# A change to a kernel

A Trainium2 kernel in raw Bass. Each change is traced through the code before it is run; then its result is given, and at the end why.

## The inputs

From the reference program:

~~~python
D_MODEL = 2048
BATCH = 1
SEQ = 512
DEPTH = 1
DEC_BATCH = 8
DEC_SEQ = 4
PAST_LEN = 2048
PAGE_SIZE = 128
D_MIX = D_MODEL
N_GROUPS = 4
D_GROUP = D_MIX // N_GROUPS
HEAD_DIM = 64
N_HEADS_FOX = D_GROUP // HEAD_DIM
N_HEADS_SB = D_GROUP // HEAD_DIM
POOL_WINDOWS = (2, 4, 8, 16)
POOL_MAX = max(POOL_WINDOWS)
POOL_CH = D_GROUP // len(POOL_WINDOWS)
CONV_W = 4
LRU_BLOCKS = 8
LRU_BLOCK_DIM = D_GROUP // LRU_BLOCKS
LRU_C = 8.0
D_FF = 4 * D_MODEL
D_IN = 9 * D_GROUP + N_HEADS_FOX
QBLOCK = 128
FORGET_BIAS = 2.0
EPS = 1e-6
kernel_name = 'hybrid_pool_rglru_fox_stickbreak_step'
~~~

The reference program's inputs, by name, type and shape:

~~~text
x_prompt: float32 [1, 512, 2048]
x_sample: float32 [8, 4, 2048]
cache_fox_kv: float32 [1, 160, 128, 2, 8, 64]
cache_fox_logf: float32 [1, 160, 128, 8]
cache_sb_kv: float32 [1, 160, 128, 2, 8, 64]
state_pool: float32 [1, 8, 15, 512]
state_conv: float32 [1, 8, 3, 512]
state_lru: float32 [1, 8, 512]
page_table: int32 [8, 16]
norm1_g: float32 [1, 2048]
w_in: float32 [1, 2048, 4616]
pool_w: float32 [1, 4, 128, 128]
pool_scale: float32 [1, 512]
conv_w: float32 [1, 4, 512]
conv_b: float32 [1, 512]
lru_wa: float32 [1, 8, 64, 64]
lru_ba: float32 [1, 512]
lru_wx: float32 [1, 8, 64, 64]
lru_bx: float32 [1, 512]
lru_lambda: float32 [1, 512]
fox_bf: float32 [1, 8]
fox_q_g: float32 [1, 64]
fox_k_g: float32 [1, 64]
out_g: float32 [1, 2048]
w_out: float32 [1, 2048, 2048]
norm2_g: float32 [1, 2048]
w_up: float32 [1, 2048, 8192]
w_down: float32 [1, 8192, 2048]
~~~

## The kernel

This version passes the check below. Parts that the changes do not touch are left out, as marked.

~~~python
from contextlib import ExitStack
import numpy as np
import concourse.bass as bass
from concourse import mybir
F32 = mybir.dt.float32
F32R = mybir.dt.float32r
I32 = mybir.dt.int32
ALU = mybir.AluOpType
ACT = mybir.ActivationFunctionType
AX_X = mybir.AxisListType.X
P = 128
D_MODEL, D_GROUP, D_FF = 2048, 512, 8192
SEQ, DEC_BATCH, DEC_SEQ = 512, 8, 4
NEW = DEC_BATCH * DEC_SEQ
TOK = SEQ + NEW
HALF = TOK // 2
PAGE, PAST = 128, 2048
PAGES = PAST // PAGE
POOL_PAGES = 160
HEADS, HEAD_DIM = 8, 64
PAIRS = HEADS // 2
KEYS = PAST + NEW
KT = D_MODEL // P
GT = D_GROUP // P
ROWS = 32
POOL_MAX, CONV_W = 16, 4
LRU_C = 8.0
EPS = 1e-6
MASKED = -1.0e30
CHUNK = 2048
IN_GROUPS, OUT_GROUPS, FF_CHUNKS = 9, 4, 16
C_IN = 1
C_OUT = C_IN + 4 * IN_GROUPS
C_MLP = C_OUT + 4 * OUT_GROUPS
CHUNKS = C_MLP + 8 * FF_CHUNKS
U_POOL, X_LRU, G_LRU, FQ, FK, FV, SQ, SK, SV = range(9)
Y_POOL, Y_LRU, Y_SB, Y_FOX = U_POOL, X_LRU, G_LRU, FQ
_W = [("norm1", 16), ("norm2", 16), ("out_g", 16), ("pool_scale", 4), ("conv_w", 16), ("conv_b", 4),
# ... lines 39 to 43 left out
N_PARAM = _at
_K = [("ident", P), ("ones", P), ("same_head", P), ("fox_mask", P), ("sb_mask", P),
# ... lines 46 to 50 left out
N_CONST = _at
def build_step(nc, xT, weights, params, consts, neg_head, neg_seq, pool_w, lru_w, state_pool,
# ... lines 53 to 55 left out
    BASE = 16512
    A_CONST = BASE
    A_RAW = A_CONST + 8192
    A_PROJ = A_RAW + 6 * CHUNK * 4
    SLOT = GT * TOK * 4
    A_ACT = A_PROJ + IN_GROUPS * SLOT
    A_END = 229344
    A_KEEP = A_END - 29824
    def at(name, shape, dt, offset):
        return nc.alloc_sbuf_tensor_at(name, shape, dt, offset=offset)
    class Region:
        def __init__(self, start, end):
            self.next, self.end = start, end
        def take(self, name, shape, dt=F32):
            size = int(np.prod(shape[1:])) * 4
            t = at(name, shape, dt, self.next)
            self.next += (size + 31) // 32 * 32
            assert self.next <= self.end, (name, self.next, self.end)
            return t
# ... lines 75 to 82 left out
    w_raw = [r.take(f"w_raw{i}", [P, CHUNK]) for i in range(2)]
    w_hi = [r.take(f"w_hi{i}", [P, CHUNK], F32R) for i in range(2)]
    w_lo = [r.take(f"w_lo{i}", [P, CHUNK], F32R) for i in range(2)]
    proj = at("proj", [P, IN_GROUPS, GT, TOK], F32, A_PROJ)
    act_hi = at("act_hi", [P, KT, TOK], F32R, A_ACT)
    act_lo = at("act_lo", [P, KT, TOK], F32R, A_ACT + KT * TOK * 4)
    x_in = at("x_in", [P, KT, TOK], F32, A_PROJ + 5 * SLOT)
    r = Region(A_PROJ, A_PROJ + SLOT)
    n1_tmp = [r.take(f"n1_tmp{i}", [P, TOK]) for i in range(4)]
    r = Region(A_KEEP, A_END)
    q_pad = [r.take(f"q_pad{x}", [P, DEC_BATCH, PAIRS, ROWS]) for x in range(2)]
    v_new = [r.take(f"v_new{x}", [NEW, D_GROUP]) for x in range(2)]
    k_new = [r.take(f"k_new{x}", [P, PAIRS, NEW]) for x in range(2)]
    log_decay = r.take("log_decay", [DEC_BATCH * HEADS, KEYS])
    neg_seq_sb = r.take("neg_seq_sb", [DEC_BATCH * HEADS, DEC_BATCH * P])
    neg_head_sb = r.take("neg_head_sb", [HEADS, HEADS * P])
    r = Region(A_ACT, A_KEEP)
    lx = r.take("lx", [P, GT, TOK])
    lr = r.take("lr", [P, GT, TOK])
# ... lines 102 to 110 left out
    seq_h = r.take("seq_h", [P, GT, DEC_BATCH, DEC_SEQ + 1])
    r = Region(A_KEEP, A_END)
    pool_w_sb = r.take("pool_w_sb", [P, GT, P])
    lru_w_sb = r.take("lru_w_sb", [P, 2, GT, P])
# ... lines 115 to 119 left out
    pool_d = [r.take(f"pool_d{i}", [P, TOK]) for i in range(2)]
    r = Region(A_ACT, A_KEEP)
    v_tok = [r.take(f"v_tok{x}", [P, GT, D_GROUP]) for x in range(2)]
    pf = [r.take(f"pf{i}", [P, SEQ]) for i in range(3)]
    ps = [r.take(f"ps{i}", [P, SEQ]) for i in range(2)]
    pa = [r.take(f"pa{i}", [P, SEQ]) for i in range(2)]
    pc = [r.take(f"pc{i}", [P, SEQ]) for i in range(2)]
    ptf = [r.take(f"ptf{i}", [P, SEQ]) for i in range(2)]
    pts = [r.take(f"pts{i}", [P, SEQ]) for i in range(2)]
    stat = r.take("stat", [P, 3, 4])
    c_prompt = r.take("c_prompt", [HEADS, SEQ])
    r = Region(A_PROJ + G_LRU * SLOT, A_PROJ + (G_LRU + 1) * SLOT)
    sq_tmp = [r.take(f"sq_tmp{i}", [P, TOK]) for i in range(2)]
    rs_tmp = [r.take(f"rs_tmp{i}", [P, TOK]) for i in range(2)]
    r = Region(A_PROJ + 4 * SLOT, A_KEEP)
    k_ring = r.take("k_ring", [P, 2, 4, PAIRS, PAGE])
    v_ring = r.take("v_ring", [P, PAGES, D_GROUP])
    s_fox = r.take("s_fox", [P, KEYS])
    s_z = r.take("s_z", [P, KEYS])
    s_l = r.take("s_l", [P, KEYS])
    s_r = r.take("s_r", [P, KEYS])
    p_t = r.take("p_t", [P, 2, 4, P])
    o_sb = r.take("o_sb", [P, P])
    q_now = [r.take(f"q_now{x}", [P, PAIRS, ROWS]) for x in range(2)]
    neg_now = r.take("neg_now", [DEC_BATCH * HEADS, P])
    dstat = r.take("dstat", [P, 4])
    hid_hi = at("hid_hi", [P, 2, GT, TOK], F32R, A_PROJ)
    hid_lo = at("hid_lo", [P, 2, GT, TOK], F32R, A_PROJ + 2 * SLOT)
    x_res = at("x_res", [P, KT, TOK], F32, A_PROJ + 4 * SLOT)
    r = Region(A_PROJ + 8 * SLOT, A_ACT)
    n2_tmp = [r.take(f"n2_tmp{i}", [P, TOK]) for i in range(4)]
    bank = ctx.enter_context(nc.psum_tensor("bank", [P, 8, 512], F32))
    def pair_of(n):
        q = n % 4
        return bank[:, 2 * q:2 * q + 2, 0:HALF]
    def cc(name, a=0, n=1):
        return const[:, CONST[name] + a:CONST[name] + a + n]
    ident, ones, same_head = cc("ident", 0, P), cc("ones", 0, P), cc("same_head", 0, P)
    def pcol(name, k=0):
        return par[:, PARAM[name] + k:PARAM[name] + k + 1]
    D_NBA, D_NBX, D_SPL, D_FQ = 0, 4, 8, 12
    D_LE = 16
    def sem(name):
        return ctx.enter_context(nc.semaphore(name))
# ... lines 164 to 215 left out
    outs = sem("outs")
    f_score, s_score = sem("f_score"), sem("s_score")
    f_max = sem("f_max")
    f_exp = sem("f_exp")
    f_prob, s_prob = sem("f_prob"), sem("s_prob")
    s_ln = sem("s_ln")
    s_diff = sem("s_diff")
    f_pt, s_pt = sem("f_pt"), sem("s_pt")
    f_ptsb, s_ptsb = sem("f_ptsb"), sem("s_ptsb")
    f_av, s_av = sem("f_av"), sem("s_av")
    f_y, s_y = sem("f_y"), sem("s_y")
    q_staged, s_staged = sem("q_staged"), sem("s_staged")
    k_loaded = [sem(f"k_loaded{i}") for i in range(2)]
    v_loaded = [sem(f"v_loaded{i}") for i in range(4)]
    ld_ready = sem("ld_ready")
    d_rinv = sem("d_rinv")
    d_sp = sem("d_sp")
    d_sum = sem("d_sum")
    d_score = sem("d_score")
    d_copied = sem("d_copied")
    d_max = sem("d_max")
    d_exp = sem("d_exp")
    d_ln = sem("d_ln")
    d_diff = sem("d_diff")
    d_wgt = sem("d_wgt")
    d_pt = sem("d_pt")
    d_ptsb = sem("d_ptsb")
    d_av = sem("d_av")
    d_o = sem("d_o")
    d_ot = sem("d_ot")
    d_y = sem("d_y")
    xr_in = sem("xr_in")
    sq_in = sem("sq_in")
    hid_h = sem("hid_h")
    hid_l = sem("hid_l")
    n_outs = [0]
    class Own:
        def __init__(self, eng, s):
            self.eng, self.s, self.n = eng, s, 0
        def then(self, ins):
            ins.then_inc(self.s, 1)
            self.n += 1
            return self.n
        def wait(self, n=None):
            self.eng.wait_ge(self.s, self.n if n is None else n)
    ENGINES = 5
    def end_stage(eng, n):
        eng.sem_inc(stage_end, 1)
        eng.wait_ge(stage_end, ENGINES * n)
    def load_chunk(sp, c0, i=0, step=0):
        if not (c0 < 2 and step == 0):
            sp.wait_ge(w_low, c0 - 1 + step * i)
        sp.dma_start(w_raw[c0 % 2][:], weights[bass.ds(c0 + step * i, 1)].rearrange("a p n -> (a p) n")
                     ).then_inc(w_loaded[c0 % 2], 16)
    def high_part(act, c0, i=0, step=0):
        act.wait_ge(w_loaded[c0 % 2], 16 * (c0 // 2 + 1) + 8 * step * i)
        if not (c0 < 2 and step == 0):
            act.wait_ge(strips, 4 * (c0 - 1) + 4 * step * i)
        nc.scalar.activation(w_hi[c0 % 2][:], w_raw[c0 % 2][:], ACT.Copy).then_inc(w_high, 1)
    def low_part(dve, c0, i=0, step=0):
        dve.wait_ge(w_high, c0 + 1 + step * i)
        nc.vector.tensor_tensor(w_lo[c0 % 2][:], w_raw[c0 % 2][:], w_hi[c0 % 2][:].bitcast(F32),
                                ALU.subtract).then_inc(w_low, 1)
    def multiply(pe, c0, rhs_hi, rhs_lo, first, last, i=0, step=0, tile0=None, split=None):
        if split:
            pe.wait_ge(a_low, split)
        pe.wait_ge(w_low, c0 + 1 + step * i)
        hi = w_hi[c0 % 2][:].rearrange("p (k n) -> p k n", k=4)
        lo = w_lo[c0 % 2][:].rearrange("p (k n) -> p k n", k=4)
        for m in range(4):
            n, per = tile0
# ... lines 287 to 291 left out
            for k in range(4):
                cols = slice(m * P, m * P + P)
                begin, end = first and k == 0, last and k == 3
                for h in range(2):
                    t = slice(h * HALF, h * HALF + HALF)
# ... lines 297 to 304 left out
    def square_tiles(act, src, t0, tiles, tmp, k0, ready):
        for t in tiles:
            k = k0 + t
            ready(act, t)
            if t >= t0 + 2:
                act.wait_ge(summed, k - 1)
            elif t0 > 0:
                act.wait_ge(a_low, k - 1)
            nc.scalar.activation(tmp[t % 2][:], src(t), ACT.Square).then_inc(squares, 1)
    def norm_act(act, own, src, jobs, tmp, k0, j0, ready, between=None, squared=False):
        for j, (t0, n) in enumerate(jobs):
            if not squared:
                square_tiles(act, src, t0, range(t0, t0 + n), tmp, k0, ready)
            if between:
                between()
            act.wait_ge(sums_out, j0 + j + 1)
            if t0 > 0:
                act.wait_ge(normed, k0 + t0)
            rs = tmp[3][:].rearrange("p (h t) -> p h t", h=2)
            nc.scalar.activation(rs, bank[:, 0:2, 0:HALF], ACT.Ln, scale=1.0 / (n * P), bias=EPS
                                 ).then_inc(own.s, 1)
            own.n += 1
            own.wait()
            nc.scalar.activation(rs, rs, ACT.Exp, scale=-0.5).then_inc(rstd, 1)
            for t in range(t0, t0 + n):
                act.wait_ge(normed, k0 + t + 1)
                nc.scalar.activation(act_hi[:, t], tmp[t % 2][:], ACT.Copy).then_inc(a_high, 1)
    def sum_tiles(dve, t0, tiles, tmp, k0):
        for t in tiles:
            dve.wait_ge(squares, k0 + t + 1)
            if t == t0:
                nc.vector.tensor_copy(tmp[2][:], tmp[t % 2][:]).then_inc(summed, 1)
            else:
                dve.wait_ge(summed, k0 + t)
                nc.vector.tensor_tensor(tmp[2][:], tmp[2][:], tmp[t % 2][:], ALU.add).then_inc(summed, 1)
    def norm_dve(dve, src, gain, jobs, tmp, k0, j0, between=None, summed_up=False):
        for j, (t0, n) in enumerate(jobs):
            if not summed_up:
                if j > 0:
                    dve.wait_ge(sums_out, j0 + j)
                sum_tiles(dve, t0, range(t0, t0 + n), tmp, k0)
            if between:
                between()
            dve.wait_ge(rstd, j0 + j + 1)
            dve.wait_ge(summed, k0 + t0 + n)
            def low(t):
                dve.wait_ge(a_high, k0 + t + 1)
                nc.vector.tensor_tensor(act_lo[:, t], tmp[t % 2][:], act_hi[:, t].bitcast(F32),
                                        ALU.subtract).then_inc(a_low, 1)
            for t in range(t0, t0 + n):
                if t >= t0 + 2:
                    dve.wait_ge(a_low, k0 + t - 1)
                nc.vector.scalar_tensor_tensor(out=tmp[t % 2][:], in0=src(t), scalar=gain(t), in1=tmp[3][:],
                                               op0=ALU.mult, op1=ALU.mult).then_inc(normed, 1)
                if t > t0:
                    low(t - 1)
            low(t0 + n - 1)
            dve.wait_ge(a_low, k0 + t0 + n)
    def norm_pe(pe, jobs, tmp, k0, j0):
        for j, (t0, n) in enumerate(jobs):
            pe.wait_ge(summed, k0 + t0 + n)
            if j0 + j > 0:
                pe.wait_ge(rstd, j0 + j)
            for h in range(2):
                ins = nc.tensor.matmul(bank[:, h, 0:HALF], ones, tmp[2][:, h * HALF:h * HALF + HALF],
                                       start=True, stop=True)
            ins.then_inc(sums_out, 1)
    NORM1 = [(0, KT)]
    NORMY = [(GT * g, GT) for g in range(4)]
    NORM2 = [(0, KT)]
    y_slot = [Y_POOL, Y_LRU, Y_FOX, Y_SB]
    def y_src(t):
        return proj[:, y_slot[t // GT], t % GT]
    T_OUT = 1 + 4 * IN_GROUPS
    T_MLP = T_OUT + 4 * OUT_GROUPS
    T_LAST = T_MLP + 20 * FF_CHUNKS - 16
    UNITS = 4 * HEADS
    block = ctx.enter_context(nc.Block())
    @block.sync
    def _(sp):
# ... lines 385 to 389 left out
        load_chunk(sp, 1)
        with sp.Fori(0, (C_OUT - 1) // 2) as i:
            load_chunk(sp, 2, i, 2)
            load_chunk(sp, 3, i, 2)
        load_chunk(sp, C_OUT + 1)
        end_stage(sp, 1)
        sp.dma_start(pool_w_sb[:], pool_w).then_inc(small_in, 16)
# ... lines 397 to 423 left out
        for b in range(DEC_BATCH):
            sp.dma_start(log_decay[HEADS * b:HEADS * b + HEADS, PAST + DEC_SEQ * b:PAST + DEC_SEQ * b + DEC_SEQ],
                         logit[:, SEQ + DEC_SEQ * b:SEQ + DEC_SEQ * b + DEC_SEQ]).then_inc(table_in, 16)
        sp.wait_ge(outs, 16 * n_outs[0])
        sp.wait_ge(table_in, 16 * 8)
        end_stage(sp, 3)
        sp.dma_start(ids[:], page_ids).then_inc(table_in, 16)
        sp.wait_ge(table_in, 16 * 9)
        def load_keys(b, x, cache, first):
            for blk in range(4):
                for j in range(4):
                    page = sp.value_load(ids[0:1, bass.ds(PAGES * b + 4 * blk + j, 1)], min_val=0, max_val=POOL_PAGES - 1)
                    if j == 0 and not (first and blk < 2):
                        sp.wait_ge(d_score, 10 * b + 5 * x + (blk - 1 if blk >= 2 else blk - 2))
                    sp.dma_start(k_ring[:, blk % 2, j].rearrange("p h k -> p (h k)"),
                                 cache[bass.ds(page, 1)].rearrange("a p n -> (a p) n")).then_inc(k_loaded[blk % 2], 16)
        load_keys(0, 0, fox_k, True)
        load_keys(0, 1, sb_k, False)
        with sp.Fori(1, DEC_BATCH) as b:
            load_keys(b, 0, fox_k, False)
            load_keys(b, 1, sb_k, False)
        end_stage(sp, 4)
        for q in range(4):
            sp.dma_start(x_res[:, 4 * q:4 * q + 4], xT[:, 4 * q:4 * q + 4]).then_inc(xr_in, 16)
        with sp.Fori(0, (CHUNKS - C_OUT - 2) // 2) as i:
            load_chunk(sp, C_OUT + 2, i, 2)
            load_chunk(sp, C_OUT + 3, i, 2)
        if (CHUNKS - C_OUT) % 2:
            load_chunk(sp, CHUNKS - 1)
        for q in range(4):
            sp.wait_ge(evac_b, 4 + T_LAST + 4 * (q + 1))
            sp.dma_start(y_out[:, 4 * q:4 * q + 4], x_res[:, 4 * q:4 * q + 4]).then_inc(outs, 16)
            n_outs[0] += 1
        sp.wait_ge(outs, 16 * n_outs[0])
    @block.gpsimd
    def _(pool):
        own = Own(pool, pool_own)
        pool.wait_ge(consts_in, 32)
        end_stage(pool, 1)
        PRE = POOL_MAX - 1
        own.then(nc.gpsimd.memset(psum_a[:, 0:POOL_MAX], 0.0))
        own.then(nc.gpsimd.memset(psum_b[:, 0:POOL_MAX], 0.0))
        pool.wait_ge(small_in, 16 * 5)
        nc.gpsimd.tensor_copy(ext_pool[:, :, :, PRE:],
                              proj[:, U_POOL, :, SEQ:].rearrange("p g (b t) -> p g b t", b=DEC_BATCH)
                              ).then_inc(ext_ready, 1)
        for g in range(GT):
            w = 2 ** (g + 1)
            u = proj[:, U_POOL, g]
            if g >= 2:
                pool.wait_ge(gate_mm, 8 + g - 1)
            d = pool_d[g % 2]
            own.wait()
            own.then(nc.gpsimd.tensor_copy(psum_a[:, POOL_MAX:], u[:, 0:SEQ]))
            own.wait()
            pool.wait_ge(ext_ready, 2)
            own.then(nc.gpsimd.tensor_copy(pseq_a[:], ext_pool[:, g]))
            a, b, sa, sb_ = psum_a, psum_b, pseq_a, pseq_b
# ... lines 482 to 497 left out
            own.wait()
            nc.gpsimd.tensor_tensor(d[:], d[:], u, ALU.subtract).then_inc(pool_diff, 1)
        pool.wait_ge(pool_diff, GT)
        end_stage(pool, 2)
        own.then(nc.gpsimd.memset(log_decay[:, PAST:], 0.0))
        for x in range(2):
            own.then(nc.gpsimd.memset(q_pad[x][:], 0.0))
        own.wait()
        pool.sem_inc(q_cleared, 1)
        pool.dma_start(idx[:], page_rows).then_inc(lf_gather, 16)
        pool.wait_ge(lf_gather, 16)
        own.then(nc.gpsimd.tensor_scalar(idx[:], idx[:], float(HEADS), par[0:DEC_BATCH * HEADS, PARAM["head_row"]:PARAM["head_row"] + 1],
                                         ALU.mult, ALU.add))
        own.wait()
        for j in range(PAGES):
            nc.gpsimd.indirect_dma_start(log_decay[:, PAGE * j:PAGE * j + PAGE], None, logf_cache,
                                         bass.IndirectOffsetOnAxis(ap=idx[:, j:j + 1], axis=0)).then_inc(lf_gather, 16)
        pool.wait_ge(lf_gather, 16 * (PAGES + 1))
        pool.sem_inc(lf_rows, 1)
        end_stage(pool, 3)
        def load_values(b, x, cache, first):
            for blk in range(4):
                for j in range(4):
                    page = pool.value_load(ids[0:1, bass.ds(PAGES * b + 4 * blk + j, 1)], min_val=0, max_val=POOL_PAGES - 1)
                    if j == 0 and not first:
                        pool.wait_ge(d_av, 10 * b + 5 * x + blk - 4)
                    pool.dma_start(v_ring[:, 4 * blk + j], cache[bass.ds(page, 1)].rearrange("a p n -> (a p) n")
                                 ).then_inc(v_loaded[blk], 16)
        def stage(b, first):
            if not first:
                pool.wait_ge(d_score, 10 * b - 5)
            nc.gpsimd.tensor_copy(q_now[0][:], q_pad[0][:, bass.ds(b, 1)].rearrange("p a h r -> p (a h) r")
                                  ).then_inc(q_staged, 1)
            nc.gpsimd.tensor_copy(neg_now[:], neg_seq_sb[:, bass.ds(b * P, P)]).then_inc(q_staged, 1)
            if not first:
                load_values(b - 1, 1, sb_v, False)
                pool.wait_ge(d_score, 10 * b)
            nc.gpsimd.tensor_copy(q_now[1][:], q_pad[1][:, bass.ds(b, 1)].rearrange("p a h r -> p (a h) r")
                                  ).then_inc(s_staged, 1)
            load_values(b, 0, fox_v, first)
        pool.wait_ge(table_in, 16 * 9)
        stage(0, True)
        with pool.Fori(1, DEC_BATCH) as b:
            stage(b, False)
        load_values(DEC_BATCH - 1, 1, sb_v, False)
        end_stage(pool, 4)
    @block.scalar
    def _(act):
        own = Own(act, act_own)
        def f(out, in_, func, **kw):
            return nc.scalar.activation(out, in_, func, **kw)
        act.sem_inc(evac_a, 4)
        act.wait_ge(consts_in, 32)
        def first_parts():
            high_part(act, 0)
            high_part(act, 1)
        norm_act(act, own, lambda t: x_in[:, t], NORM1, n1_tmp, 0, 0,
                 lambda e, t: e.wait_ge(x_loaded[t // 4], 16), first_parts)
        act.wait_ge(strips, 4)
        f(logit[:, 0:HALF], bank[0:HEADS, 0, 0:HALF], ACT.Copy).then_inc(evac_a, 1)
        high_part(act, 2)
        with act.Fori(0, IN_GROUPS) as g:
            for j in range(4):
                if j == 3:
                    for m in range(4):
                        act.wait_ge(strips, 4 * (C_IN + 3) + m + 1 + 16 * g)
                        f(proj[:, bass.ds(g, 1), m, 0:HALF].rearrange("p a t -> p (a t)"), pair_of(1 + m)[:, 0], ACT.Copy
                          ).then_inc(evac_a, 1)
                high_part(act, C_IN + j + 2, g, 4)
        act.wait_ge(evac_a, 4 + T_OUT)
        act.wait_ge(w_high, C_OUT + 2)
        end_stage(act, 1)
        e1 = derived[:, 16:20]
# ... lines 571 to 588 left out
        f(lm[:], lm[:], ACT.Sqrt).then_inc(mult_ready, 1)
        act.wait_ge(gelu_arg, 1)
        f(li[:], proj[:, G_LRU], ACT.Square).then_inc(gelu_in, 1)
        act.wait_ge(gelu_arg, 2)
        f(li[:], li[:], ACT.Tanh, scale=0.7978845608028654).then_inc(gelu_tanh, 1)
        act.wait_ge(src_out, 32)
        for g in range(GT):
            act.wait_ge(gate_mm, 8 + g + 1)
            f(proj[:, Y_POOL, g].rearrange("p (h t) -> p h t", h=2), pair_of(g), ACT.Copy,
              scale=pcol("pool_scale", g)).then_inc(gate_read, 1)
        act.wait_ge(gate_read, 12)
        end_stage(act, 2)
        lf_e = rs_tmp[0][0:HEADS]
        own.then(f(lf_e, logit[:], ACT.Abs, bias=par[0:HEADS, PARAM["fox_b"]:PARAM["fox_b"] + 1]))
        own.wait()
        own.then(f(lf_e, lf_e, ACT.Exp, scale=-1.0))
        own.wait()
        f(lf_e, lf_e, ACT.Ln, bias=1.0).then_inc(lf_ln, 1)
        act.wait_ge(new_lf, 1)
        def v_store(n):
            act.wait_ge(v_turned, n + 1)
            x, tt = divmod(n, 5)
            if tt < 4:
                f(v_tok[x][:, tt], bank[:, 4 + n % 4], ACT.Copy).then_inc(v_stored, 1)
            else:
                f(v_new[x][:], bank[0:NEW, 4 + n % 4], ACT.Copy).then_inc(v_stored, 1)
        for t in range(8):
            src = proj[:, (FQ, FK)[t // 4], t % 4]
            if t >= 2:
                act.wait_ge(head_sum, t - 1)
            f(sq_tmp[t % 2][:], src, ACT.Square).then_inc(head_sq, 1)
            v_store(t)
            act.wait_ge(head_sum, t + 1)
            if t >= 2:
                act.wait_ge(head_norm, t - 1)
            rs = rs_tmp[t % 2][:].rearrange("p (h t) -> p h t", h=2)
            own.then(f(rs, bank[:, 2 * (t % 2):2 * (t % 2) + 2, 0:HALF], ACT.Ln, scale=1.0 / HEAD_DIM, bias=EPS))
            own.wait()
            f(rs, rs, ACT.Exp, scale=-0.5).then_inc(head_rs, 1)
        v_store(8)
        v_store(9)
        nc.scalar.preload_act_table_set("natural_log_exp_and_others")
        for i in range(UNITS + 4):
            if i < UNITS:
                n = (i % 4 + 1) * P
                act.wait_ge(f_max, i + 1)
                if i >= 3:
                    act.wait_ge(f_pt, i - 2)
                f(pf[i % 3][:, 0:n], bank[:, i % 2, 0:n], ACT.Exp, bias=stat[:, i % 3, 0:1],
                  accum_out=stat[:, i % 3, 1:2]).then_inc(f_exp, 1)
                act.wait_ge(s_score, i + 1)
                if i >= 2:
                    act.wait_ge(s_prob, i - 1)
                a = pa[i % 2][:, 0:n]
# ... lines 643 to 654 left out
            if i >= 4:
# ... lines 656 to 658 left out
                act.wait_ge(s_av, k + 1)
                f(proj[o:o + HEAD_DIM, Y_SB, h // 2, P * q:P * q + P], bank[o:o + HEAD_DIM, 7, 0:P], ACT.Copy
                  ).then_inc(s_y, 1)
        act.wait_ge(s_y, UNITS)
        end_stage(act, 3)
        def fox_exp(b):
            act.wait_ge(d_max, b + 1)
            f(s_fox[:], s_fox[:], ACT.Exp, bias=dstat[:, 0:1], accum_out=dstat[:, 1:2]).then_inc(d_exp, 1)
        def sb_logs(b, base, per, first=False):
            act.wait_ge(d_copied, 10 * b + 10)
            s = act_own
            f(s_l[:], s_z[:], ACT.Abs).then_inc(s, 1)
            turn_store(b, 0, (0, 1), first)
            act.wait_ge(s, base + 1 + per)
            f(s_l[:], s_l[:], ACT.Exp, scale=-1.0).then_inc(s, 1)
            turn_store(b, 0, (2,), first)
            act.wait_ge(s, base + 2 + per)
            f(s_l[:], s_l[:], ACT.Ln, bias=1.0).then_inc(d_ln, 1)
            turn_store(b, 0, (3, 4), first)
        def sb_weights(b):
            act.wait_ge(d_diff, b + 1)
            f(s_z[:], s_z[:], ACT.Exp).then_inc(d_wgt, 1)
        def turn_store(b, x, groups, first=False):
            for g in groups:
                G = 10 * b + 5 * x + g
                act.wait_ge(d_pt, G + 1)
                if g >= 2:
                    act.wait_ge(d_av, G - 1)
                elif not first:
                    act.wait_ge(d_av, G - 2 * g)
                if g < 4:
                    f(p_t[:, g % 2], bank[:, 5 + g % 2].rearrange("p (j r) -> p j r", j=4), ACT.Copy).then_inc(d_ptsb, 1)
                else:
                    f(p_t[0:NEW, 0, 0], bank[0:NEW, 5, 0:P], ACT.Copy).then_inc(d_ptsb, 1)
        base = own.n
        fox_exp(0)
        sb_logs(0, base, 0, True)
        sb_weights(0)
        with act.Fori(1, DEC_BATCH) as b:
            fox_exp(b)
            turn_store(b - 1, 1, range(5))
            sb_logs(b, base, 2 * b)
            sb_weights(b)
        turn_store(DEC_BATCH - 1, 1, range(5))
        own.n = base + 2 * DEC_BATCH
        act.wait_ge(d_ptsb, 10 * DEC_BATCH)
        end_stage(act, 4)
        norm_act(act, own, y_src, NORMY, n2_tmp, KT, 1, lambda e, t: None)
        for g in range(OUT_GROUPS):
            for j in range(4):
                high_part(act, C_OUT + 4 * g + j + 2)
            square_tiles(act, lambda t: x_res[:, t], 0, range(4 * g, 4 * g + 4), n2_tmp, 2 * KT,
                         lambda e, t: e.wait_ge(evac_b, 4 + T_OUT + t + 1))
        norm_act(act, own, lambda t: x_res[:, t], NORM2, n2_tmp, 2 * KT, 5, None, squared=True)
        def up(c0, t0, h0_, slot, i=0, step=0):
            per = 20 * step // 8
            hp = step // 2
            for j in range(4):
                if j == 3:
                    def relu(m):
                        act.wait_ge(strips, 4 * (c0 + 3) + m + 1 + 4 * step * i)
                        if not (h0_ + m < 2 and step == 0):
                            act.wait_ge(sq_in, h0_ + m - 1 + hp * i)
                        r2 = n2_tmp[m % 2][:].rearrange("p (h t) -> p h t", h=2)
                        out = pair_of(t0 + m)
                        f(r2[:, 0], out[:, 0], ACT.Relu).then_inc(evac_a, 1)
                        f(r2[:, 1], out[:, 1], ACT.Relu).then_inc(evac_b, 1)
                    def high(m):
                        act.wait_ge(sq_in, h0_ + m + 1 + hp * i)
                        f(hid_hi[:, slot, m], n2_tmp[2 + m % 2][:], ACT.Copy).then_inc(hid_h, 1)
                    relu(0)
                    for m in range(1, 4):
                        relu(m)
                        high(m - 1)
                    high(3)
                if not (c0 + j + 2 >= CHUNKS and step == 0):
                    high_part(act, c0 + j + 2, i, step)
        def down(c0, i=0, step=0):
            for j in range(4):
                if not (c0 + j + 2 >= CHUNKS and step == 0):
                    high_part(act, c0 + j + 2, i, step)
        up(C_MLP, T_MLP, 0, 0)
# ... lines 741 to 749 left out
    def _(dve):
# ... lines 751 to 754 left out
        def first_parts():
            low_part(dve, 0)
            low_part(dve, 1)
# ... lines 758 to 769 left out
        dve.wait_ge(evac_b, 4 + T_OUT)
        dve.wait_ge(w_low, C_OUT + 2)
        end_stage(dve, 1)
        PRE = CONV_W - 1
# ... lines 774 to 790 left out
            def tap(k):
                return par[:, PARAM["conv_w"] + 4 * k + g:PARAM["conv_w"] + 4 * k + g + 1]
# ... lines 793 to 828 left out
        def by_seq(t):
            return t[:, :, SEQ:].rearrange("p g (b t) -> p g b t", b=DEC_BATCH)
# ... lines 831 to 836 left out
        def row(t):
            return t[:].rearrange("p g b t -> p (g b t)")
# ... lines 839 to 859 left out
        dve.wait_ge(lf_ln, 1)
        v.tensor_tensor(logit[:], sq_tmp[1][0:HEADS], rs_tmp[0][0:HEADS], ALU.subtract).then_inc(new_lf, 1)
        dve.wait_ge(new_lf, 1)
        v.tensor_tensor_scan(c_prompt[:], ones[0:HEADS, 0:1].to_broadcast([HEADS, SEQ]), logit[:, 0:SEQ], 0.0,
# ... lines 864 to 880 left out
        for i in range(UNITS + 4):
# ... lines 882 to 892 left out
            if 1 <= i <= UNITS:
# ... lines 894 to 906 left out
                own.wait()
                v.tensor_tensor(a, z, c, ALU.subtract).then_inc(s_diff, 1)
            if 3 <= i < UNITS + 3:
                k = i - 3
# ... lines 911 to 924 left out
        v.tensor_tensor_scan(log_decay[:], ones[0:n_rows, 0:1].to_broadcast([n_rows, KEYS]), log_decay[:], 0.0,
                             ALU.mult, ALU.add).then_inc(ld_ready, 1)
        def copy_scores(b, x, first=False):
            dst = (s_fox, s_z)[x]
            if not first:
                dve.wait_ge(d_pt, 10 * b + 5 * x - 5)
            for blk in range(5):
                dve.wait_ge(d_score, 10 * b + 5 * x + blk + 1)
                n = 512 if blk < 4 else NEW
                v.tensor_copy(dst[:, 512 * blk:512 * blk + n], bank[:, blk, 0:n]).then_inc(d_copied, 1)
            dve.wait_ge(d_copied, 10 * b + 5 * x + 5)
        def fox_max(b):
            v.tensor_reduce(dstat[:, 0:1], s_fox[:], AX_X, ALU.max, negate=True).then_inc(d_max, 1)
        def sb_sums(b):
            dve.wait_ge(d_ln, b + 1)
            v.scalar_tensor_tensor(out=s_l[:], in0=s_z[:], scalar=0.0, in1=s_l[:], op0=ALU.max, op1=ALU.add
                                   ).then_inc(d_sp, 1)
            dve.wait_ge(d_sp, b + 1)
            v.tensor_tensor_scan(s_r[:, ::-1], ones[:, 0:1].to_broadcast([P, KEYS]), s_l[:, ::-1], 0.0,
                                 ALU.mult, ALU.add).then_inc(d_sum, 1)
            dve.wait_ge(d_sum, b + 1)
            v.tensor_tensor(s_z[:], s_z[:], s_r[:], ALU.subtract).then_inc(d_diff, 1)
        def out_rows(b, x, first=False):
            u = 2 * b + x
            if x == 0:
                dve.wait_ge(d_exp, b + 1)
                v.reciprocal(dstat[:, 2:3], dstat[:, 1:2]).then_inc(d_rinv, 1)
                dve.wait_ge(d_rinv, b + 1)
            dve.wait_ge(d_av, 5 * u + 5)
            if not first:
                dve.wait_ge(d_ot, u)
            if x == 0:
                v.tensor_scalar(o_sb[:], bank[:, 7, 0:P], dstat[:, 2:3], None, ALU.mult).then_inc(d_o, 1)
            else:
                v.tensor_copy(o_sb[:], bank[:, 7, 0:P]).then_inc(d_o, 1)
        def out_features(b, x):
            dve.wait_ge(d_ot, 2 * b + x + 1)
            turned = bank[:, 7, P:2 * P].rearrange("p (a r) -> p a r", a=PAIRS)
            for h in range(2):
                o = HEAD_DIM * h
                v.tensor_copy(proj[o:o + HEAD_DIM, (Y_FOX, Y_SB)[x], :, bass.ds(SEQ + DEC_SEQ * b, DEC_SEQ)],
                              turned[o:o + HEAD_DIM, :, DEC_SEQ * h:DEC_SEQ * h + DEC_SEQ]).then_inc(d_y, 1)
        copy_scores(0, 0, True)
# ... lines 968 to 973 left out
            fox_max(b)
            out_features(b - 1, 0)
            out_rows(b - 1, 1)
            copy_scores(b, 1)
            out_features(b - 1, 1)
            sb_sums(b)
            out_rows(b, 0)
        out_features(DEC_BATCH - 1, 0)
        out_rows(DEC_BATCH - 1, 1)
        out_features(DEC_BATCH - 1, 1)
        dve.wait_ge(d_y, 4 * DEC_BATCH)
        end_stage(dve, 4)
        norm_dve(dve, y_src, lambda t: pcol("out_g", t), NORMY, n2_tmp, KT, 1)
        def add_to_x(c0, t0, first_tile, i=0, step=0):
            for m in range(4):
                n = t0 + m
                x = x_res[:, first_tile + m]
                dve.wait_ge(strips, 4 * c0 + m + 1 + 4 * step * i)
                dve.wait_ge(evac_b, n + 1 + step * 40 // 16 * i)
                for h, free in enumerate((evac_a, evac_b)):
                    t = slice(h * HALF, h * HALF + HALF)
                    v.tensor_tensor(x[:, t], x[:, t], pair_of(n)[:, h], ALU.add).then_inc(free, 1)
        dve.wait_ge(xr_in, 64)
        for g in range(OUT_GROUPS):
            c = C_OUT + 4 * g
            for j in range(4):
                if j == 3:
# ... lines 1001 to 1004 left out
        def up(c0, t0, h0_, slot, i=0, step=0):
            hp, per = step // 2, step * 40 // 16
            for j in range(4):
                if j == 3:
                    def square(m):
                        dve.wait_ge(evac_b, 4 + t0 + m + 1 + per * i)
                        if not (h0_ + m < 2 and step == 0):
                            dve.wait_ge(hid_l, h0_ + m - 1 + hp * i)
                        v.tensor_tensor(n2_tmp[2 + m % 2][:], n2_tmp[m % 2][:], n2_tmp[m % 2][:], ALU.mult
                                        ).then_inc(sq_in, 1)
                    def low(m):
                        dve.wait_ge(hid_h, h0_ + m + 1 + hp * i)
                        v.tensor_tensor(hid_lo[:, slot, m], n2_tmp[2 + m % 2][:], hid_hi[:, slot, m].bitcast(F32),
                                        ALU.subtract).then_inc(hid_l, 1)
                    square(0)
                    for m in range(1, 4):
                        square(m)
                        low(m - 1)
                    low(3)
                if not (c0 + j + 2 >= CHUNKS and step == 0):
                    low_part(dve, c0 + j + 2, i, step)
        def down(c0, t0, i=0, step=0):
            for j in range(4):
                add_to_x(c0 + j, t0 + 4 * j, 4 * j, i, step)
                if not (c0 + j + 2 >= CHUNKS and step == 0):
                    low_part(dve, c0 + j + 2, i, step)
        up(C_MLP, T_MLP, 0, 0)
# ... lines 1032 to 1040 left out
    def _(pe):
# ... lines 1042 to 1056 left out
        with pe.Fori(0, IN_GROUPS) as g:
            for j in range(4):
                multiply(pe, C_IN + j, act_hi[:, 4 * j:4 * j + 4], act_lo[:, 4 * j:4 * j + 4], j == 0, j == 3,
                         g, 4, (1, 4))
        pe.wait_ge(strips, 4 * C_OUT)
        end_stage(pe, 1)
        pe.wait_ge(small_in, 16 * 5)
# ... lines 1064 to 1078 left out
        def turn_values(n):
            x, tt = divmod(n, 5)
            if n >= 4:
                pe.wait_ge(v_stored, n - 3)
            rows = P if tt < 4 else NEW
            for ft in range(GT):
                ins = nc.tensor.transpose(bank[0:rows, 4 + n % 4, P * ft:P * ft + P],
                                          proj[:, (FV, SV)[x], ft, P * tt:P * tt + rows], ident)
            ins.then_inc(v_turned, 1)
# ... lines 1088 to 1103 left out
        def scores(i, x):
            h, q = divmod(i, 4)
            o, n = HEAD_DIM * (h % 2), P * (q + 1)
            s = bank[:, 2 * x + i % 2, 0:n]
            if x == 0:
                mm(s, neg_head_sb[:, P * h:P * h + P], c_prompt[:, 0:n], start=True, stop=False)
            mm(s, proj[o:o + HEAD_DIM, (FQ, SQ)[x], h // 2, P * q:P * q + P],
               proj[o:o + HEAD_DIM, (FK, SK)[x], h // 2, 0:n], start=(x == 1), stop=False)
            mm(s[:, P * q:n], ident, cc(("fox_mask", "sb_mask")[x], 0, P), start=False, stop=True
               ).then_inc((f_score, s_score)[x], 1)
        def turn(k, x):
            src, n = (pf[k % 3], ps[k % 2])[x], k % 4 + 1
            for j in range(n):
                ins = nc.tensor.transpose(bank[:, 4 + x, P * j:P * j + P], src[:, P * j:P * j + P], ident)
            ins.then_inc((f_pt, s_pt)[x], 1)
        def weigh(k, x):
            h, q = divmod(k, 4)
            o = HEAD_DIM * (h % 2)
            src = (ptf, pts)[x][k % 2]
            for j in range(q + 1):
                ins = mm(bank[o:o + HEAD_DIM, 6 + x, 0:P], v_tok[x][:, j, HEAD_DIM * h:HEAD_DIM * h + HEAD_DIM],
                         src[:, P * j:P * j + P], start=(j == 0), stop=(j == q))
            ins.then_inc((f_av, s_av)[x], 1)
# ... lines 1127 to 1155 left out
                weigh(k, 1)
        pe.wait_ge(s_av, UNITS)
        end_stage(pe, 3)
        def seq_scores(b, x, first=False):
            u = 2 * b + x
            if x == 0:
                pe.wait_ge(q_staged, 2 * b + 2)
            else:
                pe.wait_ge(s_staged, b + 1)
            for blk in range(5):
                n = 512 if blk < 4 else NEW
                if blk < 4:
                    pe.wait_ge(k_loaded[blk % 2], 128 * u + 64 * (blk // 2 + 1))
                if not first:
                    pe.wait_ge(d_copied, 5 * u + blk - 4)
                s = bank[:, blk, 0:n]
                if x == 0:
                    mm(s, neg_now[:], log_decay[:, 512 * blk:512 * blk + n], start=True, stop=False)
                for a in range(PAIRS):
                    rhs = k_ring[:, blk % 2, :, a] if blk < 4 else k_new[x][:, a]
                    ins = mm(bank[ROWS * a:ROWS * a + ROWS, blk, 0:n], q_now[x][:, a], rhs, start=(x == 1),
                             stop=(blk < 4))
                if blk == 4:
                    masks = cc(("fox_new", "sb_new")[x], 0, DEC_BATCH * NEW)
                    ins = mm(s, ident, masks[:, bass.ds(NEW * b, NEW)], start=False, stop=True)
                ins.then_inc(d_score, 1)
        def seq_turn(b, x, g, first):
            G = 10 * b + 5 * x + g
            if g >= 2:
                pe.wait_ge(d_ptsb, G - 1)
            elif not first:
                pe.wait_ge(d_ptsb, G - 2 * g)
            src = (s_fox, s_z)[x]
            if g < 4:
                for j in range(4):
                    c = PAGE * (4 * g + j)
                    ins = nc.tensor.transpose(bank[:, 5 + g % 2, P * j:P * j + P], src[:, c:c + PAGE], ident)
            else:
                ins = nc.tensor.transpose(bank[0:NEW, 5, 0:P], src[:, PAST:KEYS], ident)
            ins.then_inc(d_pt, 1)
        def seq_weigh(b, x, g, first):
            u = 2 * b + x
            if g < 4:
                pe.wait_ge(d_ptsb, 5 * u + g + (1 if g < 3 else 2))
                pe.wait_ge(v_loaded[g], 64 * (u + 1))
            if g == 0 and not first:
                pe.wait_ge(d_y, 2 * u)
            for j in range(4 if g < 4 else 1):
                for a in range(PAIRS):
                    rows, cols = slice(ROWS * a, ROWS * a + ROWS), slice(P * a, P * a + P)
                    if g < 4:
                        w, vals = p_t[:, g % 2, j, rows], v_ring[:, 4 * g + j, cols]
                    else:
                        w, vals = p_t[0:NEW, 0, 0, rows], v_new[x][:, cols]
                    ins = mm(bank[rows, 7, 0:P], w, vals, start=(g == 0 and j == 0), stop=(g == 4))
            ins.then_inc(d_av, 1)
        def seq_output(b, x, first=False):
            pe.wait_ge(*((d_exp, b + 1) if x == 0 else (d_wgt, b + 1)))
            seq_turn(b, x, 0, first)
            for g in range(1, 5):
                seq_turn(b, x, g, first)
                seq_weigh(b, x, g - 1, first)
            seq_weigh(b, x, 4, first)
        def turn_output(b, x):
            pe.wait_ge(d_o, 2 * b + x + 1)
            nc.tensor.transpose(bank[:, 7, P:2 * P], o_sb[:], ident).then_inc(d_ot, 1)
# ... lines 1222 to 1225 left out
        with pe.Fori(1, DEC_BATCH) as b:
            seq_scores(b, 0)
            turn_output(b - 1, 0)
            seq_output(b - 1, 1)
            seq_scores(b, 1)
            turn_output(b - 1, 1)
            seq_output(b, 0)
        turn_output(DEC_BATCH - 1, 0)
        seq_output(DEC_BATCH - 1, 1)
        turn_output(DEC_BATCH - 1, 1)
        pe.wait_ge(d_ot, 2 * DEC_BATCH)
        end_stage(pe, 4)
        norm_pe(pe, NORMY, n2_tmp, KT, 1)
        pe.wait_ge(rstd, 5)
        for g in range(OUT_GROUPS):
            for j in range(4):
                multiply(pe, C_OUT + 4 * g + j, act_hi[:, 4 * j:4 * j + 4], act_lo[:, 4 * j:4 * j + 4], j == 0, j == 3,
                         tile0=(T_OUT + 4 * g, 0), split=KT + 4 * (j + 1))
        norm_pe(pe, NORM2, n2_tmp, 2 * KT, 5)
        pe.wait_ge(rstd, 6)
        def up(c0, t0, i=0, step=0):
            for j in range(4):
                multiply(pe, c0 + j, act_hi[:, 4 * j:4 * j + 4], act_lo[:, 4 * j:4 * j + 4], j == 0, j == 3,
                         i, step, (t0, step * 40 // 16), split=2 * KT + 4 * (j + 1))
        def down(c0, t0, h0_, slot, i=0, step=0):
            pe.wait_ge(hid_l, h0_ + 4 + step // 2 * i)
            for j in range(4):
                multiply(pe, c0 + j, hid_hi[:, slot], hid_lo[:, slot], True, True, i, step,
                         (t0 + 4 * j, step * 40 // 16))
# ... lines 1255 to 1266 left out
    def put(name, a):
        c[:, CONST[name]:CONST[name] + a.shape[1]] = a
# ... lines 1269 to 1279 left out
    _, g, t = np.indices((P, GT, POOL_MAX))
# ... lines 1281 to 1288 left out
def kernel(**inputs):
# ... lines 1290 to 1292 left out
    def feature_major(x, lead):
        x = np.moveaxis(x, -1, 0)
        return np.ascontiguousarray(np.swapaxes(x.reshape((-1, P) + x.shape[1:]), 0, 1))
    x = np.concatenate([a["x_prompt"].reshape(SEQ, D_MODEL), a["x_sample"].reshape(NEW, D_MODEL)])
    def tiles(w, n):
        r, c = w.shape
        return w.reshape(r // 512, 4, P, c // n, n).transpose(3, 0, 2, 1, 4).reshape(c // n, r // 512, P, 4 * n)
# ... lines 1300 to 1309 left out
    weights = np.concatenate([logits, tiles(heads, 512).reshape(-1, P, CHUNK),
                              tiles(a["w_out"][0], 512).reshape(-1, P, CHUNK)] + mlp)
    def cols(v):
        return v.reshape(-1, P).T
    pad = np.zeros((P, 1), np.float32)
    pad[:HEADS, 0] = a["fox_bf"][0]
    head_row = (np.arange(P) % HEADS).astype(np.float32)[:, None]
    params = np.concatenate([
        cols(a["norm1_g"][0]), cols(a["norm2_g"][0]), cols(a["out_g"][0]), cols(a["pool_scale"][0]),
        cols(a["conv_w"][0]), cols(a["conv_b"][0]), cols(a["lru_ba"][0]), cols(a["lru_bx"][0]),
        cols(a["lru_lambda"][0]), np.tile(a["fox_q_g"][0], 2)[:, None], np.tile(a["fox_k_g"][0], 2)[:, None],
        pad, head_row], axis=1)
    assert params.shape == (P, N_PARAM)
    def block_diagonal(w):
        out = np.zeros((P, GT, P), np.float32)
        for n in range(8):
            o = 64 * (n % 2)
            out[o:o + 64, n // 2, o:o + 64] = w[n]
        return out
    def cache(c):
        c = c[0]
        k = c[:, :, 0].reshape(-1, PAGE, PAIRS, 2, HEAD_DIM).transpose(0, 3, 4, 2, 1).reshape(-1, P, PAIRS * PAGE)
        return np.ascontiguousarray(k), np.ascontiguousarray(c[:, :, 1].reshape(-1, PAGE, D_GROUP))
    fox_k, fox_v = cache(a["cache_fox_kv"])
    sb_k, sb_v = cache(a["cache_sb_kv"])
# ... lines 1335 to 1355 left out
    args = {k: nc.dram_tensor(k, v.shape, mybir.dt.from_np(v.dtype), kind="ExternalInput").ap() for k, v in arrays.items()}
    args |= {k: nc.dram_tensor(k, s, F32, kind="ExternalOutput").ap() for k, s in shapes.items()}
    build_step(nc, **args)
    got = run_bass_kernel_spmd(nc, [arrays], core_ids=[0]).results[0]
    def tokens_major(y):
        y = np.swapaxes(y, 0, 1)
        return np.moveaxis(y.reshape((-1,) + y.shape[2:]), 0, -1)
# ... lines 1363 to 1366 left out
    def new(v):
        return v[SEQ:].reshape((1, DEC_BATCH, DEC_SEQ) + v.shape[1:])
# ... lines 1369 to 1375 left out
~~~

## The check

Each version is built for the chip and then run in the instruction-level simulator with its race detector on. The run must end, and the outputs must be finite and agree with the reference within bounds. A version can fail by a data race, a semaphore race, a deadlock, NaN or inf, wrong values, a read of memory that it has not written, or a refusal by the build. The simulator fills memory that was never written with NaN and refuses most reads of bytes that still belong to an earlier tile.

## Change 1, to the kernel above

~~~diff
--- before.py
+++ after.py
@@ -132,11 +132,12 @@
     sq_tmp = [r.take(f"sq_tmp{i}", [P, TOK]) for i in range(2)]
     rs_tmp = [r.take(f"rs_tmp{i}", [P, TOK]) for i in range(2)]
     r = Region(A_PROJ + 4 * SLOT, A_KEEP)
-    k_ring = r.take("k_ring", [P, 2, 4, PAIRS, PAGE])
-    v_ring = r.take("v_ring", [P, PAGES, D_GROUP])
+    v_ring = [r.take(f"v_ring{x}", [P, PAGES, D_GROUP]) for x in range(2)]
     s_fox = r.take("s_fox", [P, KEYS])
     s_z = r.take("s_z", [P, KEYS])
     s_l = r.take("s_l", [P, KEYS])
+    r = Region(A_RAW, A_PROJ)
+    k_ring = r.take("k_ring", [P, 4, 4, PAIRS, PAGE])
     s_r = r.take("s_r", [P, KEYS])
     p_t = r.take("p_t", [P, 2, 4, P])
     o_sb = r.take("o_sb", [P, P])
@@ -225,8 +226,8 @@
     f_av, s_av = sem("f_av"), sem("s_av")
     f_y, s_y = sem("f_y"), sem("s_y")
     q_staged, s_staged = sem("q_staged"), sem("s_staged")
-    k_loaded = [sem(f"k_loaded{i}") for i in range(2)]
-    v_loaded = [sem(f"v_loaded{i}") for i in range(4)]
+    k_loaded = [sem(f"k_loaded{i}") for i in range(4)]
+    v_loaded = [[sem(f"v_loaded{x}_{i}") for i in range(4)] for x in range(2)]
     ld_ready = sem("ld_ready")
     d_rinv = sem("d_rinv")
     d_sp = sem("d_sp")
@@ -244,6 +245,9 @@
     d_o = sem("d_o")
     d_ot = sem("d_ot")
     d_y = sem("d_y")
+    again_in = sem("again_in")
+    again_high = sem("again_high")
+    again_low = sem("again_low")
     xr_in = sem("xr_in")
     sq_in = sem("sq_in")
     hid_h = sem("hid_h")
@@ -433,18 +437,21 @@
             for blk in range(4):
                 for j in range(4):
                     page = sp.value_load(ids[0:1, bass.ds(PAGES * b + 4 * blk + j, 1)], min_val=0, max_val=POOL_PAGES - 1)
-                    if j == 0 and not (first and blk < 2):
-                        sp.wait_ge(d_score, 10 * b + 5 * x + (blk - 1 if blk >= 2 else blk - 2))
-                    sp.dma_start(k_ring[:, blk % 2, j].rearrange("p h k -> p (h k)"),
-                                 cache[bass.ds(page, 1)].rearrange("a p n -> (a p) n")).then_inc(k_loaded[blk % 2], 16)
+                    if j == 0 and not first:
+                        sp.wait_ge(d_score, 10 * b + 5 * x + blk - 4)
+                    sp.dma_start(k_ring[:, blk, j].rearrange("p h k -> p (h k)"),
+                                 cache[bass.ds(page, 1)].rearrange("a p n -> (a p) n")).then_inc(k_loaded[blk], 16)
         load_keys(0, 0, fox_k, True)
         load_keys(0, 1, sb_k, False)
         with sp.Fori(1, DEC_BATCH) as b:
             load_keys(b, 0, fox_k, False)
             load_keys(b, 1, sb_k, False)
         end_stage(sp, 4)
+        for c in (C_OUT, C_OUT + 1):
+            sp.dma_start(w_raw[c % 2][:], weights[c:c + 1].rearrange("a p n -> (a p) n")).then_inc(again_in, 16)
         for q in range(4):
             sp.dma_start(x_res[:, 4 * q:4 * q + 4], xT[:, 4 * q:4 * q + 4]).then_inc(xr_in, 16)
+        sp.wait_ge(again_low, 2)
         with sp.Fori(0, (CHUNKS - C_OUT - 2) // 2) as i:
             load_chunk(sp, C_OUT + 2, i, 2)
             load_chunk(sp, C_OUT + 3, i, 2)
@@ -520,9 +527,9 @@
                 for j in range(4):
                     page = pool.value_load(ids[0:1, bass.ds(PAGES * b + 4 * blk + j, 1)], min_val=0, max_val=POOL_PAGES - 1)
                     if j == 0 and not first:
-                        pool.wait_ge(d_av, 10 * b + 5 * x + blk - 4)
-                    pool.dma_start(v_ring[:, 4 * blk + j], cache[bass.ds(page, 1)].rearrange("a p n -> (a p) n")
-                                 ).then_inc(v_loaded[blk], 16)
+                        pool.wait_ge(d_av, 10 * b + 5 * x + blk - 9)
+                    pool.dma_start(v_ring[x][:, 4 * blk + j], cache[bass.ds(page, 1)].rearrange("a p n -> (a p) n")
+                                 ).then_inc(v_loaded[x][blk], 16)
         def stage(b, first):
             if not first:
                 pool.wait_ge(d_score, 10 * b - 5)
@@ -530,16 +537,15 @@
                                   ).then_inc(q_staged, 1)
             nc.gpsimd.tensor_copy(neg_now[:], neg_seq_sb[:, bass.ds(b * P, P)]).then_inc(q_staged, 1)
             if not first:
-                load_values(b - 1, 1, sb_v, False)
                 pool.wait_ge(d_score, 10 * b)
             nc.gpsimd.tensor_copy(q_now[1][:], q_pad[1][:, bass.ds(b, 1)].rearrange("p a h r -> p (a h) r")
                                   ).then_inc(s_staged, 1)
             load_values(b, 0, fox_v, first)
+            load_values(b, 1, sb_v, first)
         pool.wait_ge(table_in, 16 * 9)
         stage(0, True)
         with pool.Fori(1, DEC_BATCH) as b:
             stage(b, False)
-        load_values(DEC_BATCH - 1, 1, sb_v, False)
         end_stage(pool, 4)
     @block.scalar
     def _(act):
@@ -598,6 +604,7 @@
               scale=pcol("pool_scale", g)).then_inc(gate_read, 1)
         act.wait_ge(gate_read, 12)
         end_stage(act, 2)
+        nc.scalar.preload_act_table_set("natural_log_exp_and_others")
         lf_e = rs_tmp[0][0:HEADS]
         own.then(f(lf_e, logit[:], ACT.Abs, bias=par[0:HEADS, PARAM["fox_b"]:PARAM["fox_b"] + 1]))
         own.wait()
@@ -627,7 +634,6 @@
             f(rs, rs, ACT.Exp, scale=-0.5).then_inc(head_rs, 1)
         v_store(8)
         v_store(9)
-        nc.scalar.preload_act_table_set("natural_log_exp_and_others")
         for i in range(UNITS + 4):
             if i < UNITS:
                 n = (i % 4 + 1) * P
@@ -703,6 +709,9 @@
         own.n = base + 2 * DEC_BATCH
         act.wait_ge(d_ptsb, 10 * DEC_BATCH)
         end_stage(act, 4)
+        act.wait_ge(again_in, 2 * 16)
+        for c in (C_OUT, C_OUT + 1):
+            f(w_hi[c % 2][:], w_raw[c % 2][:], ACT.Copy).then_inc(again_high, 1)
         norm_act(act, own, y_src, NORMY, n2_tmp, KT, 1, lambda e, t: None)
         for g in range(OUT_GROUPS):
             for j in range(4):
@@ -983,6 +992,10 @@
         out_features(DEC_BATCH - 1, 1)
         dve.wait_ge(d_y, 4 * DEC_BATCH)
         end_stage(dve, 4)
+        for c in (C_OUT, C_OUT + 1):
+            dve.wait_ge(again_high, c - C_OUT + 1)
+            v.tensor_tensor(w_lo[c % 2][:], w_raw[c % 2][:], w_hi[c % 2][:].bitcast(F32), ALU.subtract
+                            ).then_inc(again_low, 1)
         norm_dve(dve, y_src, lambda t: pcol("out_g", t), NORMY, n2_tmp, KT, 1)
         def add_to_x(c0, t0, first_tile, i=0, step=0):
             for m in range(4):
@@ -1165,14 +1178,14 @@
             for blk in range(5):
                 n = 512 if blk < 4 else NEW
                 if blk < 4:
-                    pe.wait_ge(k_loaded[blk % 2], 128 * u + 64 * (blk // 2 + 1))
+                    pe.wait_ge(k_loaded[blk], 64 * (u + 1))
                 if not first:
                     pe.wait_ge(d_copied, 5 * u + blk - 4)
                 s = bank[:, blk, 0:n]
                 if x == 0:
                     mm(s, neg_now[:], log_decay[:, 512 * blk:512 * blk + n], start=True, stop=False)
                 for a in range(PAIRS):
-                    rhs = k_ring[:, blk % 2, :, a] if blk < 4 else k_new[x][:, a]
+                    rhs = k_ring[:, blk, :, a] if blk < 4 else k_new[x][:, a]
                     ins = mm(bank[ROWS * a:ROWS * a + ROWS, blk, 0:n], q_now[x][:, a], rhs, start=(x == 1),
                              stop=(blk < 4))
                 if blk == 4:
@@ -1197,14 +1210,14 @@
             u = 2 * b + x
             if g < 4:
                 pe.wait_ge(d_ptsb, 5 * u + g + (1 if g < 3 else 2))
-                pe.wait_ge(v_loaded[g], 64 * (u + 1))
+                pe.wait_ge(v_loaded[x][g], 64 * (b + 1))
             if g == 0 and not first:
                 pe.wait_ge(d_y, 2 * u)
             for j in range(4 if g < 4 else 1):
                 for a in range(PAIRS):
                     rows, cols = slice(ROWS * a, ROWS * a + ROWS), slice(P * a, P * a + P)
                     if g < 4:
-                        w, vals = p_t[:, g % 2, j, rows], v_ring[:, 4 * g + j, cols]
+                        w, vals = p_t[:, g % 2, j, rows], v_ring[x][:, 4 * g + j, cols]
                     else:
                         w, vals = p_t[0:NEW, 0, 0, rows], v_new[x][:, cols]
                     ins = mm(bank[rows, 7, 0:P], w, vals, start=(g == 0 and j == 0), stop=(g == 4))
@@ -1235,6 +1248,7 @@
         turn_output(DEC_BATCH - 1, 1)
         pe.wait_ge(d_ot, 2 * DEC_BATCH)
         end_stage(pe, 4)
+        pe.wait_ge(again_low, 2)
         norm_pe(pe, NORMY, n2_tmp, KT, 1)
         pe.wait_ge(rstd, 5)
         for g in range(OUT_GROUPS):
~~~

### Trace

1. The hunks in order.
   - Layout: `v_ring` becomes two buffers. `k_ring` grows to four blocks and moves, with `s_r`, `p_t`, `o_sb`, `q_now`, `neg_now` and `dstat`, to `Region(A_RAW, A_PROJ)`.
   - Semaphores: four `k_loaded`, 2x4 `v_loaded`, and new `again_in`, `again_high`, `again_low`.
   - SP: key waits and slots; reload of chunks C_OUT and C_OUT+1; a wait on `again_low`.
   - Pool: value waits, buffers, and the order of loads in `stage`.
   - ACT: the table preload moves to the start of stage 3; two copies into `w_hi`.
   - DVE: two subtracts into `w_lo`.
   - PE: waits and indices for keys and values; a wait on `again_low`.

2. Space. A_RAW = 16512 + 8192 = 24704, and A_PROJ = 24704 + 49152 = 73856. SLOT = 8704, so the decode region starts at 73856 + 34816 = 108672 and ends at A_KEEP = 229344 - 29824 = 199520, giving 90848 bytes. It takes 2 x 32768 + 3 x 8320 = 90496, which leaves 352 bytes. The A_RAW region takes 32768 + 8320 + 4096 + 512 + 2 x 512 + 512 + 32 = 47264 of 49152. Both `take` asserts hold.

3. What lived in A_RAW? `w_raw`, `w_hi` and `w_lo` are six buffers of 8192 bytes, exactly the 49152 bytes that the size of A_RAW names; their `Region` line is left out. The new tiles destroy chunks 37 and 38 (C_OUT = 37), which were loaded and split before stage 1 ended. Are any weight accesses still in flight when stage 4 begins? Before `end_stage(…, 1)`, ACT waits for `w_high` at C_OUT + 2, DVE for `w_low` at C_OUT + 2 and PE for `strips` at 4 x C_OUT. ACT's copies waited on the loads. Three barriers then precede the first key DMA and the first write of `q_now`, both after `end_stage(…, 3)`. This is ordered.

4. Does the enlarged `v_ring` reach live data? It spans 108672 to 174208, that is proj slots 4 to 8 and the front of the activation area. The outputs `Y_POOL`, `Y_LRU`, `Y_SB` and `Y_FOX` sit in slots 0 to 3, while `k_new`, `q_pad`, `v_new` and `log_decay` sit above A_KEEP. Prompt tiles such as `v_tok` are finished when stage 3 ends. No live bytes are touched.

5. Keys. Each block receives four DMAs, so 64 per use, and PE waits 64(u+1). At u = 0: no wait by SP, and PE waits 64. At (0,1): SP waits `d_score` at 5 + blk - 4 = blk + 1, the score of block blk at u = 0. At (1,0) it is 6 + blk, which is block blk of u = 1. At (7,1) it is 71 + blk, which is block blk of u = 14. The wait is always 5(u-1) + blk + 1.
   Could two uses fill one semaphore together? The next use is issued only after PE has passed its 64(u+1) wait and finished the matmul, so no increment of a later use is mixed in. This meets the Trainium skill's DMA page, which asks for one semaphore per in-flight slot. The operand `k_ring[:, blk, :, a]` is [P, 4, 128], matching n = 512.

6. Values. PE waits `v_loaded[x][g]` at 64(b+1). For (1,0), pool waits `d_av` at 1 + blk, the weigh of group blk at u = 0. For (1,1) it is 6 + blk, at u = 1. For (7,1) it is 66 + blk, group blk of u = 13, the previous user of `v_ring[1]`. Both buffers are fresh at b = 0. Reuse also follows the PE's wait on that same semaphore, so counts do not mix.

7. Does Pool's new order close a cycle? `stage(b)` publishes q after `d_score` 10b - 5, publishes s after 10b, then loads (b,0), needing `d_av` up to 10b - 6, and (b,1), needing up to 10b - 1. In iteration b, PE needs q of b, then performs `seq_output(b-1,1)`, raising `d_av` to 10b. That needs values (b-1,1), loaded at the end of `stage(b-1)`. The loads there need `d_av` up to 10b - 11, produced by `seq_output(b-2,1)` in iteration b-1, before `seq_scores(b-1,1)`. Concretely, `stage(1)` ends after `d_av` = 9, given by `seq_output(0,1)` in iteration 1; its values were loaded without waits by `stage(0)`. Of Pool's work `seq_scores(1,1)` needs only s of b = 1, published before any load of `stage(1)`. The last stage, b = 7, needs `d_av` 69, reached in iteration 7. No cycle appears.

8. The removed `load_values(b - 1, 1, ...)` carried `d_av` waits. Did they protect `q_now`? `q_now[0]` and `neg_now` are guarded by `d_score` 10b - 5, and `q_now[1]` by 10b, both kept. The removed waits protected only `v_ring`, now covered by step 6. Lines 1222 to 1225, the first decode calls, are left out but untouched by the diff.

9. Reload after stage 4. SP writes `w_raw[1]` and `w_raw[0]`. Are reads of `k_ring` and the moved scratch finished? DVE waited `d_y` 32, PE waited `d_ot` 16 and ACT waited `d_ptsb` 80; `d_av` was consumed by `out_rows` and the scores by `copy_scores`. All precede the barrier. ACT waits `again_in` 32, the full count of both DMAs, then writes `w_hi`. DVE waits `again_high` 1 and 2, then writes `w_lo`. PE waits `again_low` 2 before any multiply. Without that line, the old `w_low` value of 39 would have let `multiply` through at once.

10. Can chunk 39 overwrite chunk 37 too early? `load_chunk(C_OUT + 2)` waits `w_low` 38, already met, but SP first waits `again_low` 2, after both subtracts. ACT's `high_part(39)` waits `w_loaded[1]` at 320 and `strips` at 152. `w_loaded[1]` stands at 19 x 16 = 304, and the reload used `again_in`, so the count is undisturbed. 152 strips means chunk 37 is multiplied. `low_part(39)` waits `w_high` 40, standing at 39. All counters stay aligned, and SP, ACT, DVE and PE form a straight chain.

11. ACT table preload. Stage 3 uses Abs, Exp, Ln, Square and Copy. The Trainium skill's ScalarE page says `natural_log_exp_and_others` holds exp and ln together and that cheap functions are in every set. Stage 2's Tanh and Sqrt come before. No memory or count is touched.

12. Nothing found breaks an order, a count or a space limit. The riskiest new access is the reload of chunks 37 and 38 over decode scratch, with `w_low` already satisfied; `pe.wait_ge(again_low, 2)` and `sp.wait_ge(again_low, 2)` close it. The remaining risk lies in omitted layout lines. The forecast is a pass.

Verdict before the run: it passes the check (chance of passing: 88 in 100).

### Result

The version passed the check.

## Why change 1 passed

A near version read memory that it had not written, or went out of bounds:

~~~text
RuntimeError: Attempt to read data for sbuf tensor w_hi1_58 (id: 15) accessed memory that's potentially conflicting with
  - k_ring_125 (line 65, 
~~~

From that version to this one:

~~~diff
--- before.py
+++ after.py
@@ -246,4 +246,7 @@
     d_ot = sem("d_ot")
     d_y = sem("d_y")
+    again_in = sem("again_in")
+    again_high = sem("again_high")
+    again_low = sem("again_low")
     xr_in = sem("xr_in")
     sq_in = sem("sq_in")
@@ -445,6 +448,9 @@
             load_keys(b, 1, sb_k, False)
         end_stage(sp, 4)
+        for c in (C_OUT, C_OUT + 1):
+            sp.dma_start(w_raw[c % 2][:], weights[c:c + 1].rearrange("a p n -> (a p) n")).then_inc(again_in, 16)
         for q in range(4):
             sp.dma_start(x_res[:, 4 * q:4 * q + 4], xT[:, 4 * q:4 * q + 4]).then_inc(xr_in, 16)
+        sp.wait_ge(again_low, 2)
         with sp.Fori(0, (CHUNKS - C_OUT - 2) // 2) as i:
             load_chunk(sp, C_OUT + 2, i, 2)
@@ -704,4 +710,7 @@
         act.wait_ge(d_ptsb, 10 * DEC_BATCH)
         end_stage(act, 4)
+        act.wait_ge(again_in, 2 * 16)
+        for c in (C_OUT, C_OUT + 1):
+            f(w_hi[c % 2][:], w_raw[c % 2][:], ACT.Copy).then_inc(again_high, 1)
         norm_act(act, own, y_src, NORMY, n2_tmp, KT, 1, lambda e, t: None)
         for g in range(OUT_GROUPS):
@@ -984,4 +993,8 @@
         dve.wait_ge(d_y, 4 * DEC_BATCH)
         end_stage(dve, 4)
+        for c in (C_OUT, C_OUT + 1):
+            dve.wait_ge(again_high, c - C_OUT + 1)
+            v.tensor_tensor(w_lo[c % 2][:], w_raw[c % 2][:], w_hi[c % 2][:].bitcast(F32), ALU.subtract
+                            ).then_inc(again_low, 1)
         norm_dve(dve, y_src, lambda t: pcol("out_g", t), NORMY, n2_tmp, KT, 1)
         def add_to_x(c0, t0, first_tile, i=0, step=0):
@@ -1236,4 +1249,5 @@
         pe.wait_ge(d_ot, 2 * DEC_BATCH)
         end_stage(pe, 4)
+        pe.wait_ge(again_low, 2)
         norm_pe(pe, NORMY, n2_tmp, KT, 1)
         pe.wait_ge(rstd, 5)
~~~

The risk is the memory under the moved decode buffers. `k_ring` now starts at A_RAW, 24704, and runs to 57472. That span held `w_raw` and `w_hi`; `w_lo` came after it, under `s_r` and the other moved tiles. In these buffers chunks 37 and 38 (`C_OUT`, `C_OUT + 1`) were already split before stage 4.

The counters do not notice the loss: `w_low` stands at 39, so `multiply` for chunk 37 passes `w_low` 38.

The near version lacks exactly the reload lines. Its message, a read of `w_hi1` conflicting with `k_ring`, fits chunk 37, since 37 % 2 = 1; the reader is likely the first out-projection `multiply`, as the message does not name it.

Here SP loads both chunks again, ACT rebuilds `w_hi` after `again_in` 32, and DVE rebuilds `w_lo` after `again_high` 1 and 2. `sp.wait_ge(again_low, 2)` keeps chunk 39 off `w_raw[1]` until both subtracts are done. The barrier `end_stage(…, 4)` puts the reload after the last decode use.

The deciding rule comes from the code and the message: aliased bytes that another tensor has overwritten must, for most reads, be rewritten under the old name before they are read under that name, and a satisfied counter does not show that.

On a chip. No chip run of this version is shown, and a pass in the simulator leaves that open.

The trace in hindsight. The forecast was right; steps 3, 9 and 10 decided it, with 5 to 7 for the rings. Step 9 is false in saying the old `w_low` "would have let `multiply` through at once". The first out-projection call also has `split=KT + 4 * (j + 1)`, so it waits `a_low` 20, after `rstd` 5, and DVE raises those `a_low` counts behind its two subtracts. Step 12 therefore overrates the PE wait; removing it alone is not run. The rewrite itself is what closes the risk. Step 3 inferred the region's start from an omitted line; the message's `w_hi1` and `k_ring` pair agrees. Step 11's list of stage 3 functions rests partly on omitted lines. The run found no cycle in step 7's order.

To carry over. When scratch moves onto buffers holding prefetched data, check that the data is rewritten under its old name after the last scratch use and before the next read. The old semaphore counts may already be satisfied and show nothing about this.
